# A change to a kernel

A Trainium2 kernel in Tile. Each change is traced through the code before it is run; then its result is given, and at the end why.

## The inputs

From the reference program:

~~~python
D_MODEL = 1024
BATCH = 1
SEQ = 1024
DEPTH = 2
GRID_W = 64
CTX_LEN = 256
Q_BLOCK = 128
ROPE_THETA = 10000.0
EPS = 1e-6
N_MOD = 6
MLA_HEADS = 8
MLA_NOPE = 64
MLA_ROPE = 32
MLA_V = 64
MLA_Q_RANK = 384
MLA_KV_RANK = 256
POOL_WINDOWS = (2, 4, 8, 16)
POOL_WIDTH = 512
POOL_GROUP = POOL_WIDTH // len(POOL_WINDOWS)
MIX0_IN = MLA_Q_RANK + MLA_KV_RANK + MLA_ROPE + POOL_WIDTH
MIX0_OUT = MLA_HEADS * MLA_V + POOL_WIDTH
GQA_HEADS = 8
GQA_KV_HEADS = 2
GQA_HEAD_DIM = 128
GQA_GROUP = GQA_HEADS // GQA_KV_HEADS
GQA_Q_W = GQA_HEADS * GQA_HEAD_DIM
GQA_KV_W = GQA_KV_HEADS * GQA_HEAD_DIM
D_FF = 2816
CONV_W = 3
N_EVEN = (DEPTH + 1) // 2
N_ODD = DEPTH // 2
kernel_name = 'hybrid_mla_pool_gqa_convffn_dit'
_drawn_inputs = setup_inputs
def setup_inputs(seed: int = 0) -> dict:
    key = jax.random.key(seed)
    ks = iter(jax.random.split(key, 32))
    D = D_MODEL
    def normal(shape, scale=1.0):
        return jax.random.normal(next(ks), shape, jnp.float32) * scale
    def gain(shape):
        return 1.0 + 0.05 * normal(shape)
    return {
        'x': normal((BATCH, SEQ, D)),
        'c': normal((BATCH, D)),
        'ctx': normal((BATCH, CTX_LEN, D)),
        'c_ctx': normal((D,)),
        'w_mod': normal((DEPTH, D, N_MOD * D), D ** -0.5),
        'b_mod': normal((DEPTH, N_MOD * D), 0.02),
        'mix0_w_in': normal((N_EVEN, D, MIX0_IN), D ** -0.5),
        'mla_g_q': gain((N_EVEN, MLA_Q_RANK)),
        'mla_w_uq': normal((N_EVEN, MLA_Q_RANK, MLA_HEADS * (MLA_NOPE + MLA_ROPE)), MLA_Q_RANK ** -0.5),
        'mla_g_kv': gain((N_EVEN, MLA_KV_RANK)),
        'mla_w_uk': normal((N_EVEN, MLA_KV_RANK, MLA_HEADS * MLA_NOPE), MLA_KV_RANK ** -0.5),
        'mla_w_uv': normal((N_EVEN, MLA_KV_RANK, MLA_HEADS * MLA_V), MLA_KV_RANK ** -0.5),
        'pool_w': normal((N_EVEN, len(POOL_WINDOWS), POOL_GROUP, POOL_GROUP), POOL_GROUP ** -0.5),
        'pool_scale': gain((N_EVEN, POOL_WIDTH)),
        'mix0_w_out': normal((N_EVEN, MIX0_OUT, D), MIX0_OUT ** -0.5),
        'gqa_w_in': normal((N_ODD, D, GQA_Q_W + 2 * GQA_KV_W), D ** -0.5),
        'gqa_g_q': gain((N_ODD, GQA_HEAD_DIM)),
        'gqa_g_k': gain((N_ODD, GQA_HEAD_DIM)),
        'gqa_w_out': normal((N_ODD, GQA_Q_W, D), GQA_Q_W ** -0.5),
        'ffn_w_up': normal((DEPTH, D, 2 * D_FF), D ** -0.5),
        'ffn_conv_w': normal((DEPTH, CONV_W, D_FF), CONV_W ** -0.5),
        'ffn_conv_b': normal((DEPTH, D_FF), 0.02),
        'ffn_w_down': normal((DEPTH, D_FF, D), D_FF ** -0.5),
        'g_final': gain((D,)),
    }
def setup_inputs(seed=0):
    import zlib
    import numpy as np
    out = dict(_drawn_inputs(seed))
    spreads = {}
    factors = {'ctx': 3.414,
     'mla_g_q': 8.0,
     'mla_g_kv': 5.288,
     'gqa_g_q': 8.0,
     'gqa_g_k': 8.0,
     'ffn_conv_b': 5.111}
    for name, (base, spread) in spreads.items():
        noise = np.random.default_rng([zlib.crc32(name.encode()), seed]).standard_normal(out[name].shape)
        drawn = base * np.exp(spread * noise) if base else spread * noise
        out[name] = __import__('jax').numpy.asarray(drawn.astype(out[name].dtype))
    for name, factor in factors.items():
        out[name] = (out[name] * factor).astype(out[name].dtype)
    return out
~~~

## The kernel

This version passes the check below. Parts that the changes do not touch are left out, as marked.

~~~python
from itertools import cycle, repeat
import numpy as np
import concourse.bass as bass
import concourse.tile as tile
from concourse import mybir
F32 = mybir.dt.float32
F32R = mybir.dt.float32r
BF16 = mybir.dt.bfloat16
AF = mybir.ActivationFunctionType
ALU = mybir.AluOpType
AX = mybir.AxisListType
PSUM = bass.MemoryType.PSUM
# ... lines 13 to 27 left out
ENGINES = {mybir.EngineType.PE, mybir.EngineType.DVE, mybir.EngineType.Activation, mybir.EngineType.Pool}
CH = {0: (0, 512), 1: (512, 512), 2: (1024, 256)}
# ... lines 30 to 32 left out
def f32(ap):
    return ap.bitcast(F32)
def backbone(tc, a):
    nc = tc.nc
    V, S, P, PE, dma = nc.vector, nc.scalar, nc.gpsimd, nc.tensor, nc.sync
    live = []
    def pool(name, bufs, side, space=None):
# ... lines 40 to 44 left out
        live.append(cm)
# ... lines 46 to 49 left out
    def mm3(out, pairs, first=True, last=True):
        n = 3 * len(pairs)
        i = 0
        for (wh, wl), (xh, xl) in pairs:
            for w, x in ((wh, xh), (wh, xl), (wl, xh)):
                PE.matmul(out, w, x, start=first and i == 0, stop=last and i == n - 1)
# ... lines 56 to 70 left out
    wpool, _ = pool("w", 1, "left")
    def wload(src, n=1024, p=None, tag="w", bufs=2, halves=True):
        p = p or wpool
        raw = wpool.tile([128, 1024], F32, name="raw", tag="raw", bufs=2)
        dma.dma_start(raw[:, :n], src)
        def split(act=False, later=False, small=None):
            hi, lo = [p.tile([128, 1024], F32R, name=f"w{z}", tag=tag + z if halves else tag, bufs=bufs) for z in "hl"]
            if small is not None:
                small += small_split(hi, lo, raw, n)
                return hi, lo
            def low(eng=V):
                eng.tensor_sub(lo[:, :n], raw[:, :n], f32(hi[:, :n]))
                return hi, lo
            if act:
                S.copy(hi[:, :n], raw[:, :n])
            else:
                P.tensor_scalar(out=hi[:, :n], in0=raw[:, :n], scalar1=1.0, scalar2=0.0, op0=ALU.mult, op1=ALU.add)
            return low if later else low()
        return split
# ... lines 90 to 95 left out
    def wsplit(src, n=1024, **kw):
        return wload(src, n, **kw)()
    def wk(w, k, m0=0, m1=128):
        return tuple(x[:, k * 128 + m0 : k * 128 + m1] for x in w)
    class Tmp:
        def __init__(self, p, **bufs):
            self.p, self.bufs, self.turn = p, bufs, {}
        def also(self, p, *tags):
            self.turn = {t: [p] + [self.p] * self.bufs[t] for t in tags}
        def __call__(self, tag, n, dt=F32):
# ... lines 106 to 108 left out
            if tag in self.turn:
                p = self.turn[tag].pop(0)
                self.turn[tag].append(p)
# ... lines 112 to 114 left out
        def pair(self, n):
            return self("hi", n, F32R), self("lo", n, F32R)
    def newton(v, ss, n, width, tmp, dst):
        S.activation(v, ss, AF.Identity, scale=1.0 / width, bias=epst[:, 0:1])
        ln = tmp("y", n)
        S.activation(ln, v, AF.Ln)
        S.activation(dst, ln, AF.Exp, scale=-0.5)
# ... lines 122 to 126 left out
    def add_squares(xs, n, tmp, eng=None, acc=None):
        for j, x in enumerate(xs):
# ... lines 129 to 136 left out
    def squares(xs, n, tmp, eng=None, acc=None):
        acc = add_squares(xs, n, tmp, eng, acc)
        hi, lo = tmp.pair(n)
        S.copy(hi, acc)
        V.tensor_sub(lo, acc, f32(hi))
        return acc, hi, lo
    def total(sq, n, psb):
        _, hi, lo = sq
        bank = psb("ss")[:, :n]
        PE.matmul(bank, ones, hi, start=True, stop=False)
        PE.matmul(bank, ones, lo, start=False, stop=True)
# ... lines 148 to 156 left out
    def modulate(xs, r, n, m, first, tmp, dsts):
        for k, (x, dst) in enumerate(zip(xs, dsts)):
            for f in modulate1(k, x, r, n, m, first, tmp, dst):
                f()
    def modulate1(k, x, r, n, m, first, tmp, dst, pool=True, tag=None):
        even = k % 2 == 0 or not pool
        hi, lo = dst
# ... lines 164 to 166 left out
        def scale():
            t.append(tmp(tag or ("y" if even else "z"), n))
# ... lines 169 to 173 left out
        def high():
            if even:
                S.activation(hi, t[0], AF.Identity, bias=sh)
            else:
                S.copy(hi, t[0])
# ... lines 179 to 195 left out
    def load_silc(tile_of):
        sil = []
        for w in (0, 1):
            sil.append(tile_of(f"silc{w}"))
            dma.dma_start(sil[w], d_sil[w].partition_broadcast(128))
        return sil
    def mod_load(l, n, k, wm=None):
        if wm is None:
            wm = wpool.tile([128, D], F32, name="wm", tag="raw", bufs=2)
        dma.dma_start(wm, a["wmod"][l, n * 8 + k])
        return wm
    def mod_cols(l, n, k, whos, wm=None, spare="y"):
        i = n * 8 + k
        wm = wm or mod_load(l, n, k)
        for j, w in enumerate(whos):
# ... lines 211 to 224 left out
    def raw_of(mt, c):
        c0, n = CH[c]
        if mt > 6:
            if (mt, "row") not in raws:
                raws[mt, "row"] = row(1, name="raw")
# ... lines 230 to 247 left out
    def alloc_h(p, c, bufs):
        n = CH[c][1]
# ... lines 250 to 260 left out
    tmp = Tmp(xp, x=2, y=2, z=2, hi=2, lo=2, r=2, mrow=1)
# ... lines 262 to 264 left out
    def getw(i, **kw):
        if i < len(order) and order[i] not in win:
            win[order[i]] = wload(a["win0"][order[i]], **kw)
    def split(mt):
        if mt in win and callable(win[mt]):
            win[mt] = win[mt](mt not in (4, 5, 6))
    prows = {}
    def evac(mt, c, b):
        if mt < 4 and mt not in prows:
            prow = prows[mt] = row(0, name="prow")
            V.memset(prow[:, 0:PADL], 0.0)
            V.memset(prow[:, PADL + NLAT : PADC], 0.0)
            V.memset(prow[:, PADC + NCTX : PADW], 0.0)
        c0, n = CH[c]
        if mt < 4:
            o = PADL + c0 if c < 2 else PADC
            S.copy(prows[mt][:, o : o + n], b)
        elif mt < 9:
            S.copy(raw_of(mt, c), b)
        else:
            return rope_eo(b[0:32], b[32:64], c, lambda i, z: d_kr[z, 16 * i : 16 * i + 16, c0 : c0 + n], 32, 16)
    def mm_part(mt, c):
        b = psb()[:, : CH[c][1]]
        mm3(b, [(wk(win[mt], k), H[c][k]) for k in range(8)])
        return b
    def part(mt, c):
        evac(mt, c, mm_part(mt, c))
    def load_x(c):
        c0, n = CH[c]
        xin[c] = []
        for k in range(8):
            if k % 2 == 0:
                if c == 2:
                    t2 = xp.tile([128, 512], F32, name="xin", tag="xin", bufs=4)
                    dma.dma_start(t2, a["xc"][:, k : k + 2, :])
                elif c == 0 or k < 4:
                    t2 = row(k // 2 % 2, name="xin")
            if c == 1 and k > 3:
                xin[c].append(hp.tile([128, 512], F32, name="xin", tag="h", bufs=40))
                dma.dma_start(xin[c][k], a["xl"][k, :, c0 : c0 + n])
                continue
            t = t2[:, k % 2 * n : k % 2 * n + n]
            if c < 2:
                dma.dma_start(t, a["xl"][k, :, c0 : c0 + n])
            xin[c].append(t)
    def load_mod(n, half):
        res = []
        for k in range(8):
            res.append(hp.tile([128, 512], F32, name="wn", tag="h", bufs=40))
            dma.dma_start(res[-1], a["wmodn"][n, half, k])
        return res
    def mod_rows(ws):
        b = psb("mod")[:2]
        for k in range(8):
            PE.matmul(b, scol[:, k, :], ws[k], start=k == 0, stop=k == 7)
        t = tmp("mrow", 512)[:2]
        S.copy(t, b)
        return t
    def mod_turn(n, half, t, one):
        b = psb("turn")
        for m in range(4):
            PE.transpose(b[:, 2 * m : 2 * m + 2], t[:, m * 128 : m * 128 + 128], ident[:2, :2])
        i = n * 8 + half * 4
        b = b[:, :8].rearrange("p (m w) -> p m w", w=2)
        for w in (0, 1):
            V.scalar_tensor_tensor(out=mod[0, w][:, i : i + 4], in0=b[:, :, w], scalar=one, in1=bmod[:, 0, i : i + 4], op0=ALU.add, op1=ALU.add)
# ... lines 331 to 333 left out
    def shifted(c, ks):
        n, m = CH[c][1], mod[0, c // 2]
# ... lines 336 to 347 left out
    scol = cpool.tile([128, 8, 2], F32, name="scol")
    dma.dma_start(scol, a["ccol"])
    srow = wpool.tile([128, 1024], F32, name="srow", tag="raw", bufs=2)[:2]
    dma.dma_start(srow, a["cvec"])
    S.activation(scol, scol, AF.Silu)
# ... lines 353 to 356 left out
    dma.dma_start(ident, a["ident"])
    dma.dma_start(bmod, a["bmod"])
    g10 = load_mod(1, 0)
    dma.dma_start(d_sil, srow)
    getw(0)
    getw(1)
# ... lines 363 to 369 left out
    mod_turn(0, 0, t0, 0.0)
    mod_turn(1, 0, t1, 1.0)
    shifted(0, range(4))
    split(4)
    split(5)
    getw(2, p=xp, tag="w", bufs=1)
    load_x(2)
    load_x(1)
    for t, nm in ((cols, "cols"), (convw, "convw")):
        dma.dma_start(t, a[nm])
    def parts(mts, c, ks, banks):
        for k in ks:
            for mt in mts:
                if mt not in banks:
                    banks[mt] = psb()[:, : CH[c][1]]
                mm3(banks[mt], [(wk(win[mt], k), H[c][k])], first=k == 0, last=k == 7)
        if ks[-1] == 7:
            for mt in mts:
                evac(mt, c, banks[mt])
    t0 = mod_rows(g01)
    bk = {}
    parts((4, 5), 0, range(4), bk)
    mod_turn(0, 1, t0, 0.0)
    split(6)
# ... lines 394 to 399 left out
    parts((6,), 0, range(4), bk)
    mod_turn(1, 1, t1, 1.0)
# ... lines 402 to 405 left out
    parts((4, 5, 6), 0, range(4, 6), bk)
# ... lines 407 to 409 left out
    parts((4, 5, 6), 0, range(6, 8), bk)
# ... lines 411 to 415 left out
    parts((4, 5, 6), 2, range(8), {})
    parts((4, 5, 6), 1, range(8), {})
# ... lines 418 to 421 left out
    tmp = Tmp(tp, x=3, y=2, hi=2, lo=2, r=1)
    edge = tp.tile([128, 4, 16], F32, name="edge")
    dma.dma_start(edge, a["edge"])
    rt = tp.tile([128, 2, NLAT], F32, name="rt")
    dma.dma_start(rt, a["rt"])
# ... lines 427 to 430 left out
    ph = tp.tile([128, 512], F32R, name="ph")
    pl = tp.tile([128, 512], F32R, name="pl")
    class LowRank:
        def __init__(self, mts, width, gcol, c):
            self.mts, self.width, self.gcol, self.c, self.n = mts, width, gcol, c, CH[c][1]
            self.xs = [raw_of(mt, c) for mt in mts]
            self.sq = squares(self.xs, self.n, tmp, V)
        def sum(self):
            self.ss = total(self.sq, self.n, psb)
        def root(self):
            self.r = tmp("r", self.n)
            self.rest = newton(self.sq[0], self.ss, self.n, self.width, tmp, self.r)
        def apply(self):
            self.rest()
            parts = low_of(self.mts, self.c)
            for i, (x, (hi, lo)) in enumerate(zip(self.xs, parts)):
                V.scalar_tensor_tensor(out=x, in0=x, scalar=cols[:, self.gcol + i : self.gcol + i + 1], in1=self.r, op0=ALU.mult, op1=ALU.mult)
                S.copy(hi, x)
            for x, (hi, lo) in zip(self.xs, parts):
                V.tensor_sub(lo, x, f32(hi))
    def rope_eo(e, o, c, dst, rows, keep, eng=P):
        c0, n = CH[c]
        if c < 2:
            cs, sn = rt[:rows, 0, c0 : c0 + n], rt[:rows, 1, c0 : c0 + n]
            res = []
            for x, y, op in ((e, o, ALU.subtract), (o, e, ALU.add)):
                r, r2 = tmp("x", n)[:rows], tmp("y", n)[:rows]
                V.tensor_mul(r, x, cs)
                V.tensor_mul(r2, y, sn)
                eng.tensor_tensor(out=r, in0=r, in1=r2, op=op)
                res.append(r)
        else:
            res = [e, o]
        def rest():
            ps = [[t[:rows] for t in tmp.pair(n)] for _ in res]
            for r, (hi, _) in zip(res, ps):
                S.copy(hi, r)
            for i, (r, (hi, lo)) in enumerate(zip(res, ps)):
                V.tensor_sub(lo, r, f32(hi))
                dma.dma_start(dst(i, 0), f32(hi[:keep]))
                dma.dma_start(dst(i, 1), f32(lo[:keep]))
        return rest
    class PoolOut:
        def __init__(self, g):
            self.g, self.x, self.b = g, {}, {}
# ... lines 476 to 482 stand in the diff
            self.b[c] = psb()[:, : CH[c][1]]
            mm3(self.b[c], [(wk((ph, pl), self.g), self.x[c])])
# ... lines 485 to 491 stand in the diff
            dma.dma_start(d_po[self.g, 1, :, c0 : c0 + n], f32(lo))
    wqk = {}
    def qk(j, bank):
        res = []
        for x, (src, k0, nk) in enumerate(((Q, 0, 3), (KV, 3, 2))):
            for c in (2, 0, 1):
                def piece(x=x, src=src, k0=k0, nk=nk, c=c):
                    c0, n = CH[c]
                    b = bank()[:, :n]
                    mm3(b, [(wk(wqk[j], k0 + k), low[src[k], c]) for k in range(nk)])
                    parts = []
                    for i in (0, 1):
                        hi, lo = [t[0:64, c0 : c0 + n] for t in heads[(2 * j + i) % 3][x]]
                        parts.append((b[i * 64 : i * 64 + 64, :], hi, lo))
                    for r, hi, _ in parts:
                        S.copy(hi, r)
                    for r, hi, lo in parts:
                        V.tensor_sub(lo, r, f32(hi))
                    if x == 0 and c == 2:
                        for i in (0, 1):
                            h = 2 * j + i
                            for z, t in enumerate(heads[h % 3][x]):
                                dma.dma_start(f32(t[64:80, :]), d_qr[z, h * 16 : h * 16 + 16, :])
                                dma.dma_start(f32(t[80:96, :]), d_qr[2 + z, h * 16 : h * 16 + 16, :])
                res.append(piece)
        return res
    def window(mt):
        prow = prows[mt]
        wd = WINDOWS[mt]
        cur, step = prow, 1
        while step < wd:
            h0 = 1 if step == 1 else step // 2
            nxt = row(1, name="psum")
            if step == 1:
                P.tensor_add(nxt[:, 1:PADW], prow[:, 0 : PADW - 1], prow[:, 1:PADW])
                lo_, hi_ = 1, PADW
            else:
                P.tensor_add(nxt[:, lo_ + h0 : hi_ - h0], cur[:, lo_ : hi_ - 2 * h0], cur[:, lo_ + 2 * h0 : hi_])
                lo_, hi_ = lo_ + h0, hi_ - h0
            cur, step = nxt, step * 2
        def rest():
            for s0, n in ((PADL, NLAT), (PADC, NCTX)):
                V.tensor_mul(cur[:, s0 : s0 + 8], cur[:, s0 : s0 + 8], edge[:, mt, 0:8])
                V.tensor_mul(cur[:, s0 + n - 8 : s0 + n], cur[:, s0 + n - 8 : s0 + n], edge[:, mt, 8:16])
                V.scalar_tensor_tensor(
                    out=prow[:, s0 : s0 + n], in0=cur[:, s0 : s0 + n], scalar=1.0 / wd, in1=prow[:, s0 : s0 + n],
                    op0=ALU.mult, op1=ALU.subtract,
                )
# ... lines 540 to 555 stand in the diff
    def bg():
        if loaded:
            loaded.pop(0)()
        if jobs:
            j = jobs.pop(0)
            wm = mod_load(*j, tp.tile([128, D], F32, name="wm", tag="wm", bufs=1))
            loaded.append(lambda: mod_cols(*j, (0, 1), wm))
    in_order = tc.manual_schedule(engines=ENGINES)
    in_order.__enter__()
    getw(3)
    split(7)
    getw(4)
# ... lines 568 to 620 stand in the diff
            stream.pop(0)()
    fs = {}
    def eo(c):
        c0, n = CH[c]
        xs = [low[mt, c] for mt in Q]
        e, o = psb()[:, :n], psb()[:, :n]
        mm3(e, [(wk(weo, k), xs[k]) for k in range(3)])
        mm3(o, [(wk(weo, 3 + k), xs[k]) for k in range(3)])
# ... lines 629 to 647 stand in the diff
    weo = weo(True)
    bg()
    part(2, 2)
# ... lines 651 to 714 stand in the diff
    heads = {i: [[kqp.tile([128, T], F32R, name=f"{x}{i}{z}") for z in "hl"] for x in "qk"] for i in (2, 0, 1)}
    for _, k in heads.values():
        for z in (0, 1):
# ... lines 718 to 744 stand in the diff
    in_order.__exit__(None, None, None)
    close_tp()
    close_modp()
    ap, close_ap = pool("att0", 1, "right")
    vt = [ap.tile([128, 8, 128], F32R, name=f"v{t}") for t in range(10)]
    d_al = tc.dram_tile([3, 128, T], F32, name="d_al")
    class Attn:
        def __init__(self, p, psp, half, prob):
            self.p, self.ps, self.half, self.prob = p, psp, half, prob
            self.now, self.exps, self.early, self.units, self.late, self.fill = 0, [], [], [], [], []
        def bank(self, tag="S"):
            return self.ps.tile([128, 512], F32, name=tag, tag=tag, bufs={"S": 4, "T": 3}[tag])
        def slot(self, scores=None):
            self.now += 1
            todo = scores() if scores else ()
            early, self.early = self.early, []
            for f in early:
                f()
            if self.exps and self.exps[0][0] < self.now:
                _, n, f = self.exps.pop(0)
                f()
                if n < 512 and self.exps and self.exps[0][0] < self.now and self.exps[0][1] < 512:
                    self.exps.pop(0)[2]()
            for f in todo:
                f()
            first = self.units.pop(0)[1]() if self.units and self.units[0][0]() else None
            if len(self.late) >= LATE or (first is None and self.late):
                self.late.pop(0)()
            if first:
                self.late.append(first)
            if self.fill:
                self.fill.pop(0)()
# ... lines 777 to 779 left out
        def stage(self, qat, kh, kl, q0, lat, sc, *weigh):
            plan = [[(0, 0)], [(0, 512)], [(0, 1024), (1, 1024)], [(1, 0)], [(1, 512)]] if lat else [[(0, 1024), (1, 1024)]]
            rows = [self.Row(self, i, 3 if lat else 1, *sc(i)) for i in (0, 1)]
            if not lat:
                pc = wpool.tile([128, 1024], F32, name="pc", tag="raw", bufs=2)
                for i in (0, 1):
                    rows[i].p = pc[:, i * NCTX : i * NCTX + NCTX]
            for pieces in plan:
                def scores(pieces=pieces):
                    t = self.bank()
                    todo = []
                    for n, (i, kc) in enumerate(pieces):
# ... lines 792 to 794 left out
                        PE.matmul(o, qh, kh[:, ks], start=True, stop=False)
                        PE.matmul(o, qh, kl[:, ks], start=False, stop=False)
                        PE.matmul(o, ql, kh[:, ks], start=False, stop=True)
                        todo.append(lambda r=rows[i], o=o, kc=kc: r.piece(o, kc))
# ... lines 799 to 801 left out
        class Row:
            def __init__(self, at, i, n, scale, neg):
                self.at, self.i, self.n, self.scale, self.neg = at, i, n, scale, neg
                self.parts, self.ready = [], None
# ... lines 806 to 808 left out
            def piece(self, s, kc):
                mx, n, at = self.mx, self.n, self.at
                j = len(self.parts)
                self.parts.append((s, kc))
# ... lines 813 to 821 left out
                parts = self.parts if self.i == 0 else sorted(self.parts, key=lambda x: x[0].shape[-1])
                for j, (s, kc) in enumerate(parts):
                    at.exps.append((at.now, s.shape[-1], lambda s=s, kc=kc, j=j: self.exp(s, kc, j)))
            def exp(self, s, kc, j):
# ... lines 826 to 829 left out
                if j == self.n - 1:
                    self.at.early.append(self.normalise)
# ... lines 832 to 838 left out
        def weigh(self, rows, kts, pv, done):
# ... lines 840 to 843 left out
            for u in range(0, n, 2):
                def first(u=u):
                    tb = self.bank("T")
                    for j in (0, 1):
                        for i in (0, 1):
                            c = (u + j) * 128
                            PE.transpose(tb[:, (2 * j + i) * 128 : (2 * j + i) * 128 + 128], rows[i].p[:, c : c + 128], ident)
                    hi, lo = self.half("th"), self.half("tl")
                    S.copy(hi, tb)
                    V.tensor_sub(lo, tb, f32(hi))
                    def second():
                        if u == 0:
                            out.append(self.ps.tile([128, 256], F32, name="pv", tag="pv", bufs=1))
                        for j in (0, 1):
# ... lines 858 to 860 left out
                            for x, (st, mv) in enumerate(ops):
                                PE.matmul(out[0], st, mv, start=(u + j == 0 and x == 0), stop=(u + j == n - 1 and x == len(ops) - 1))
# ... lines 863 to 865 left out
                self.units.append((ready, first))
    def vpart(t, bank):
        t0 = t % 4 * 128
        b = bank()
        mm3(b, [(tuple(x[:, t0 : t0 + 128] for x in low[KV[k], t // 4]), tuple(x[:, k * 512 : k * 512 + 512] for x in wv)) for k in range(2)])
        b4 = b.rearrange("p (h d) -> p h d", d=64)
        his = [vt[t][:, par::2, par * 64 : par * 64 + 64] for par in (0, 1)]
        for par in (0, 1):
            S.copy(his[par], b4[:, par::2, :])
# ... lines 875 to 883 left out
    def prob():
        ring.append(ring.pop(0))
        return ring[-1][:, :T]
    HB = 40
    class Ring:
        def __init__(self):
            self.pools = [(cqp, "low", 25)]
            self.turn = {"h": cycle([0] * 25 + [1] * 15), "q": repeat(0)}
            self.turn.update((n, repeat(0)) for n in ("qh", "ql", "r", "th", "tl", "vo"))
            self.turn.update((n, iter([1] * 7 + [0] * 9)) for n in ("oh", "ol"))
        def tile(self, shape, dt, name, tag, bufs):
            p, tag, n = self.pools[next(self.turn[name])]
            return p.tile(shape, dt, name=name, tag=tag, bufs=n)
# ... lines 897 to 900 left out
    at.fill += [lambda t=t: vpart(t, lambda: at.bank("T")) for t in range(NV, 10)]
    A = {}
    def operand(c, k):
        hi, lo = A[c][k]
        src = f32(lo) if k < 3 else al[:, CH[c][0] : CH[c][0] + CH[c][1]]
        if k < 3:
            dma.dma_start(src, d_al[k, :, CH[c][0] : CH[c][0] + CH[c][1]])
        return small_split(hi, lo, src, CH[c][1])
    def operands(c):
        c0, n = CH[c]
        A[c] = alloc_h(hp, c, HB)
        for k in range(4, 8):
            for z, t in enumerate(A[c][k]):
                dma.dma_start(f32(t), d_po[k - 4, z, :, c0 : c0 + n])
        return [f for k in range(3) for f in operand(c, k)]
    class Out:
        def __init__(self, l, ws, groups, ops, ks):
            self.l, self.ws, self.ops, self.ks = l, ws, ops, ks
            self.jobs = [(cs, mt) for cs in groups for mt in range(8)]
            self.w, self.b = {}, {}
        def load(self, i):
            if i < len(self.jobs):
                self.w[i] = wload(self.ws[self.jobs[i][1]])
        def split(self, i, act=False, **kw):
            if i < len(self.jobs):
                self.w[i] = self.w[i](act, **kw)
        def some(self, i, c, bank, u, n):
            if u == 0:
                self.b[i, c] = bank()[:, : CH[c][1]]
            mm3(self.b[i, c], [(wk(self.w[i], k), self.ops[c][k]) for k in self.ks[u : u + n]], first=u == 0, last=u + n == 8)
        def product(self, i):
            for c in self.jobs[i][0]:
                self.some(i, c, psb, 0, 8)
# ... lines 934 to 938 left out
    for h in range(8):
        j, i = h // 2, h % 2
        if i == 0:
            if j < 3:
                wqk[j + 1] = wload(a["wqk"][j + 1], 640)
                at.fill += [lambda: None] * 4
                wqk[j + 1] = wqk[j + 1](small=at.fill)
            else:
                out0.load(0)
                at.fill += [lambda: None] * 4
                out0.split(0, small=at.fill)
        elif j < 3:
            at.fill += qk(j + 1, lambda: at.bank("T"))
        else:
            out0.load(1)
            out0.split(1, small=at.fill)
        def pv(t, h=h):
            return (vt[t][:, h, :],)
        def done(q0, last, i=i, j=j):
            def f(out):
                d0, s0 = i * 64, 64 - i * 64
                t = ap.tile([128, 256], F32, name="vo", tag="vo", bufs=1)
                S.copy(t, out)
# ... lines 962 to 964 left out
                if last and i == 1 and j < 3:
                    dma.dma_start(d_al[j], al[:, :T])
                    if j == 2:
                        at.fill += operands(0) + operands(2)
                if i == 1 and j == 3 and q0 in (256, 1024):
                    at.fill[:0] = [lambda fs=operand(q0 // 512, 3): [f() for f in fs]]
# ... lines 971 to 979 left out
    at.fill[:0] = [lambda i=i, c=c, u=u: out0.some(i, c, at.bank, u, 2) for i in (0, 1) for c in (0, 2) for u in (0, 2, 4, 6)]
    at.flush()
    while at.fill:
        at.fill.pop(0)()
# ... lines 984 to 989 left out
    for k in range(8):
        dma.dma_start(xl[k], a["xl"][k])
        if k == 0:
            dma.dma_start(xc, a["xc"])
    out0.load(2)
    hp2, _ = pool("h", 1, "left")
    hp.pools.append((hp2, "h", 15))
    keep, close_keep = pool("keep", 1, "right")
    silc = load_silc(lambda name: keep.tile([128, D], F32, name=name, tag="wx", bufs=2))
    def xs_of(c):
        c0, n = CH[c]
# ... lines 1001 to 1004 left out
    def project(ws, groups, ops, l, first, ks):
        jobs = [(g, mt) for g in range(len(groups)) for mt in range(8)]
        got = {0: first}
        def get(i):
            if i < len(jobs) and i not in got:
                got[i] = wsplit(ws[jobs[i][1]])
        for i, (g, mt) in enumerate(jobs):
            for q, c in enumerate(groups[g]):
                n = CH[c][1]
# ... lines 1014 to 1022 left out
    tmp = Tmp(np_, x=3, y=2, z=1, hi=1, lo=1)
    H = {}
    KS = (0, 2, 1, 4, 3, 6, 5, 7)
    class Norm:
        def __init__(self, l, c, first):
            self.c, self.n, self.first, self.i, self.fresh, self.late = c, CH[c][1], first, 0, {}, []
            self.m = mod[l, 1 if c == 2 else 0]
        def add(self, eng=None, tile_of=None, lag=False):
# ... lines 1031 to 1035 left out
            else:
                sq = (tile_of or tmp)("y", self.n)
                S.activation(sq, x, AF.Square)
                self.late.append(lambda e=eng or (V if self.i > 5 else P): e.tensor_add(self.acc, self.acc, sq))
# ... lines 1040 to 1042 left out
        def flush(self):
            while self.late:
                self.late.pop()()
        def split(self):
            self.flush()
            self.sq = (self.acc,) + tmp.pair(self.n)
            S.copy(self.sq[1], self.acc)
            V.tensor_sub(self.sq[2], self.acc, f32(self.sq[1]))
        def total(self):
            self.ss = total(self.sq, self.n, psb)
        def root(self):
            self.r = tmp("r", self.n)
            self.rest = newton(self.acc, self.ss, self.n, D, tmp, self.r)
# ... lines 1056 to 1060 left out
        def quick(self):
            s = {f"{x}{k}": f for k in range(8) for x, f in zip("abc", self.mod(k, k in (1, 3)))}
            for x in "a1 a0 b0 a2 c0 b2 a4 c2 b1 b4 a6 c4 c1 a3 b6 a5 c6 b5 a7 c5 b7 b3 c7 c3".split():
                s[x]()
        def mods(self, between=(), pool=True, ks=range(8), tags=(None,)):
            between = list(between)
            a, b, c = zip(*[self.mod(k, pool, None if pool and k % 2 else tags[k // 2 % len(tags)]) for k in ks])
            if not pool:
                for k in range(len(ks) + 1):
                    if between:
                        between.pop(0)()
# ... lines 1072 to 1075 left out
            for f in plan:
                if f:
                    f()
                elif between:
                    between.pop(0)()
            for f in between:
                f()
    def normed(l, c, first):
        H[c] = alloc_h(hp, c, HB)
        n = CH[c][1]
        modulate(xs_of(c), norm(xs_of(c), n, tmp, psb), n, mod[l, 1 if c == 2 else 0], first, tmp, H[c])
    def ffn(l, chunks, mods, start, finish):
# ... lines 1088 to 1092 left out
        def load(f, s):
            if f < NF and (f, s) not in W:
                W[f, s] = wload(a["wup"][l, 2 * f + s])
        def up(f, s):
            load(f, s)
# ... lines 1098 to 1104 left out
        def ahead(c):
            early[c] = psb("g")[:, : CH[c][1]]
            mm3(early[c], [(wk(W[1, 0], k), H[c][k]) for k in range(8)])
        def load_ahead():
            W[1, 0] = wload(a["wup"][l, 2], p=dp, tag="dn")
        for f in range(NF):
# ... lines 1111 to 1115 left out
            us, ts = {}, {}
            gs = {}
            def gate(c, ks=range(8)):
                n = CH[c][1]
                if f == 1 and c in early:
                    S.copy(g[:, G0[c] : G0[c] + n], early[c])
# ... lines 1122 to 1129 left out
                S.copy(g[:, G0[c] : G0[c] + n], b)
            def upper(c):
                n = CH[c][1]
                us[c] = psb("u")[:, :n]
                mm3(us[c], [(wk(W[f, 1], k), H[c][k]) for k in range(8)])
            def conv(c):
                n, o = CH[c][1], G0[c]
# ... lines 1137 to 1142 left out
                ts[c] = t2
            def mix(c):
                c0, n = CH[c]
                if c not in ts:
                    conv(c)
                s = fp.tile([128, 512], F32, name="s", tag="t", bufs=1)[:, :n]
                V.tensor_mul(s, ts[c], us[c])
                hi, lo = (x[:, c0 : c0 + n] for x in acts[f])
                S.copy(hi, s)
                V.tensor_sub(lo, s, f32(hi))
            def product(c, d, c0=None, n=None, b=None):
                if n is None:
                    c0, n = CH[c]
                b = psb("d")[:, :n] if b is None else b
                mm3(b, [(wk(W[e, 2], d), tuple(x[:, c0 : c0 + n] for x in acts[e])) for e in (f - 1, f)])
                def update():
                    x = xc[:, d, :] if c == 2 else xl[d][:, c0 : c0 + n]
                    m = mod[l, 1 if c == 2 else 0]
                    V.scalar_tensor_tensor(out=x, in0=b, scalar=m[:, 40 + d : 41 + d], in1=x, op0=ALU.mult, op1=ALU.add)
                return update
            if f == 0:
                start(gate, upper, conv, mix, lambda: down(f), load, up, mods, lambda: dp.tile([128, D], F32, name="wm", tag="dnh", bufs=2), load_ahead, ahead)
                continue
            if f == NF - 1:
                finish(gate, upper, conv, mix, lambda: down(f), product, lambda _, n: fp.tile([128, 1284], F32, name="sq", tag="g", bufs=2)[:, :n])
                break
            if 2 in chunks:
                gate(0); up(f + 1, 0); gate(2); upper(0); upper(2); mix(2)
                down(f)
                for _ in range(4 if f % 2 == 0 else EXTRA if f == 1 else 0):
                    if mods:
                        mod_cols(*mods.pop(0))
# ... lines 1175 to 1179 left out
            for _ in range(0 if f % 2 else 4):
                if mods:
                    mod_cols(*mods.pop(0))
            if f % 2 == 1:
                for c in chunks:
                    for d in range(8):
                        product(c, d)()
# ... lines 1187 to 1191 left out
    def windows(o, ends):
        def window(i, pair=None, *fs):
            if i < 15:
                o.split(i + 1, True, later=True)
            o.load(i + 2)
            if i > 8:
                o.update(i - 1, 1)
            if pair:
                n, k = pair
                (a, b, c), (a1, b1, c1) = n.mod(k, tag="hi" if k % 4 else "lo"), n.mod(k + 1)
# ... lines 1202 to 1204 left out
            while ends:
                ends.pop(0)()
            if pair:
                a1()
                b()
                ends.extend((b1, c, c1))
# ... lines 1211 to 1213 left out
    def start0(gate, upper, conv, mix, down, load, up, mods, wm_tile, *_):
# ... lines 1215 to 1217 left out
        todo = [(0, 4, k, (0, 1)) for k in range(8)] + [mods.pop(0) for _ in range(3)]
        def mod_next():
            if wms:
                mod_cols(*wms.pop(0), "hi")
            while todo and len(wms) < 2:
                j = todo.pop(0)
                wms.append((*j, mod_load(*j[:3], wm_tile())))
# ... lines 1225 to 1228 left out
        for i in range(8):
            if i == 0:
                o.split(2, True)
                o.load(3)
                o.product(2)
            if i > 2:
                o.product(i)
                o.split(i + 1, True)
                o.load(i + 2)
            if i == 1:
                o.split(3, True)
                o.load(4)
# ... lines 1241 to 1244 left out
            for _ in range(4 if i > 2 else 0):
                if lasts:
                    lasts.pop(0)()
            for _ in range((0, 1, 2, 2, 2, 2, 0, 0)[i]):
                mod_next()
        n0.split()
# ... lines 1251 to 1255 left out
        n0.root()
        n2.split()
# ... lines 1258 to 1263 left out
        n2.root()
        ends.append(n2.rest)
# ... lines 1266 to 1272 left out
        ):
            o.product(i)
            window(i, *fs)
            if i > 12:
                load(0, i - 13)
        o.product(15)
# ... lines 1279 to 1283 left out
        n1.split()
# ... lines 1285 to 1288 left out
        n1.root()
# ... lines 1290 to 1293 left out
        load(1, 0)
# ... lines 1295 to 1299 left out
        load(1, 1)
# ... lines 1301 to 1304 left out
        for _ in range(5 - EXTRA):
            mod_cols(*mods.pop(0))
        regions[-1].__exit__(None, None, None)
    def finish0(gate, upper, conv, mix, down, product, spare):
        regions.append(tc.manual_schedule(engines=ENGINES))
# ... lines 1310 to 1314 left out
        wx["k"] = wload(a["win1"][8], p=keep, tag="wx", halves=False)
# ... lines 1316 to 1320 left out
        wx["v0"] = wload(a["wv1"][0])
# ... lines 1322 to 1324 left out
        wx["v1"] = wload(a["wv1"][1])
        upper(2)
        for d in range(8):
            product(0, d)()
# ... lines 1329 to 1334 left out
        n0.split()
# ... lines 1336 to 1338 left out
        for d in range(0, 8, 2):
            b = psb("d")
            ups2 += [product(2, d + i, b=b[:, i * 256 : i * 256 + 256]) for i in (0, 1)]
# ... lines 1342 to 1344 left out
        n0.root()
# ... lines 1346 to 1349 left out
        ups = [product(1, d) for d in range(8)]
        add = lambda: n2.add(V, lag=True)
        n0.mods([lambda f=f: (f(), add()) for f in ups], tags=("hi", "lo"))
        n2.split()
# ... lines 1354 to 1359 left out
            v = vp.tile([128, 512], F32R, name=f"v1{t}", tag={4: "hi", 5: "lo", 6: "y", 7: "z"}.get(t, f"v{t}"))
# ... lines 1361 to 1367 left out
    dma.dma_start(rc, a["rc"])
    dma.dma_start(rs, a["rs"])
    k1 = [[row(g, F32R, f"k1{g}{h}") for h in "hl"] for g in (0, 1)]
    qtiles = {}
    def q_of(h, c):
        c0, n = CH[c]
# ... lines 1374 to 1384 left out
    def rope1(b, c, gcol, dst, n):
        c0 = CH[c][0]
        t = tmp("y", n)
        V.scalar_tensor_tensor(out=t, in0=b, scalar=cols[:, gcol : gcol + 1], in1=rc[:, c0 : c0 + n], op0=ALU.mult, op1=ALU.mult)
# ... lines 1389 to 1398 left out
    def getw():
        if loads:
            i = loads.pop(0)
            win[i] = wload(a["wv1"][int(i[1])] if isinstance(i, str) else a["win1"][i])
    def split(eng=P):
        i = wnext.pop(0)
        win[i] = win[i](True, True)(eng)
        getw()
    def product(mt, c, ks=range(8), b=None):
        if b is None:
            b = psb("qk")[:, : CH[c][1]]
        mm3(b, [(wk(win[mt], k), H[c][k]) for k in ks], first=ks[0] == 0, last=ks[-1] == 7)
        return b
    class Key:
        def __init__(self, g, c, b):
            self.g, self.c, self.b, self.n = g, c, b, CH[c][1]
# ... lines 1415 to 1423 left out
        def rest(self):
            c0, n = CH[self.c]
# ... lines 1426 to 1431 left out
            S.copy(k1[self.g][0][:, c0 : c0 + n], t)
        def end(self):
            c0, n = CH[self.c]
            hi, lo = (x[:, c0 : c0 + n] for x in k1[self.g])
            V.tensor_sub(lo, self.t, f32(hi))
    ssq = {}
    class Query:
        def __init__(self, h, c, b):
            self.h, self.c, self.b = h, c, b
            sq, (hi, lo) = tmp("y", 512), tmp.pair(512)
            S.activation(sq, b, AF.Square)
            S.copy(hi, sq)
            V.tensor_sub(lo, sq, f32(hi))
            self.sq = hi, lo
        def stat(self):
# ... lines 1447 to 1450 left out
            for z, x in enumerate(self.sq):
                PE.matmul(ssq[i], st, x, start=h % 4 == 0 and z == 0, stop=h % 4 == 3 and z == 1)
# ... lines 1453 to 1459 left out
        def end(self):
            if self.h % 4 == 3:
                later.append((now + 1, lambda bank=psb: scales(self.h // 4, self.c, self.r, bank)))
    wv = wx["v0"], wx["v1"]
    def values(ts, ks, banks, bank=lambda: psb("v")):
        c = ts[0] // 4
        for k in ks:
            for t in ts:
                if t not in banks:
                    banks[t] = bank()[:, :256]
                t0 = t * 128 - CH[c][0]
                mm3(banks[t], [(tuple(x[:, t0 : t0 + 128] for x in H[c][k]), tuple(x[:, (k % 4) * 256 : (k % 4) * 256 + 256] for x in wv[k // 4]))], first=k == 0, last=k == 7)
    def keep_values(ts, banks):
        for t in ts:
            hi, lo = v1_of(t)
            S.copy(hi, banks[t])
            V.tensor_sub(lo, banks[t], f32(hi))
    def roots(g, c):
        r = f32(half("r")) if g else tmp("r", 512)
        return r, newton(tmp("x", 512), ssq.pop((g, c)), 512, 128, tmp, r)
    def scales(g, c, r, bank):
        b = bank()
        for i in range(4):
            PE.transpose(b[:, i * 128 : i * 128 + 128], r[:, i * 128 : i * 128 + 128], ident)
# ... lines 1484 to 1491 left out
    def splits():
        nonlocal due
        for _ in range(due):
            split()
        due = 0
    def step(between=lambda: None):
        nonlocal old
        mt, c, b = pending.pop(0)
# ... lines 1500 to 1510 left out
    n2.root()
    n2.rest()
    n2.mods([lambda: n1.add(P)] * 8, pool=False, tags=("hi", "lo"))
    pending.append((8, 0, product(8, 0)))
    values((8, 9), range(8), bv)
    getw()
    getw()
    split(V)
    keep_values(range(4), bv)
    n1.split()
    split()
    jobs = [(8, 2), (9, 0), (9, 2), (0, 0), (8, 1), (9, 1)] + [(0, 1)] + [(h, c) for h in range(1, 8) for c in (0, 1)]
    for now, (mt, c) in enumerate(jobs):
        u = 2 if now in AGAIN else 4
        b = product(mt, c, range(u))
        if now > START:
            step(splits)
        if now in AGAIN:
            product(mt, c, range(2, 6), b)
            step()
            u = 6
        product(mt, c, range(u, 8), b)
        pending.append((mt, c, b))
        if now == 0:
            keep_values((8, 9), bv)
            n1.total()
            n1.root()
# ... lines 1538 to 1540 left out
        while later and later[0][0] < now:
            later.pop(0)[1]()
    splits()
    wv = [win["V0"], win["V1"]]
# ... lines 1545 to 1547 left out
    for c in (0, 1):
        hi, lo = q0s[c]
        S.copy(hi, q_of(0, c))
# ... lines 1551 to 1566 left out
    def qsplit(h):
        qs[h] = [wpool.tile([128, NLAT], F32R, name=f"q{z}", tag=f"w{z}", bufs=2) for z in "hl"]
# ... lines 1569 to 1577 left out
    at.fill += [lambda t=t: vfill(t) for t in (6, 7)]
    at.fill += [lambda f=f: f(lambda: at.bank("T")) for _, f in later]
    for h in range(8):
        g = h // 4
        for q0 in (0, 256, 512, 768):
            if q0 == 512:
                if h < 7:
                    at.fill += qsplit(h + 1)
                else:
                    out1.load(0)
# ... lines 1588 to 1666 left out
    tmp = Tmp(np_, x=3, y=2, z=1, hi=2, lo=2, r=2)
    def finish1(gate, upper, conv, mix, down, product, spare):
        regions.append(tc.manual_schedule(engines=ENGINES | {mybir.EngineType.SP}))
# ... lines 1670 to 1680 left out
        class Piece:
# ... lines 1682 to 1696 left out
            def split(self):
                self.flush()
                self.hi, self.lo = tmp.pair(self.n)
                S.copy(self.hi, self.acc)
                V.tensor_sub(self.lo, self.acc, f32(self.hi))
            def root(self):
                self.r = tmp("r", self.n)
                self.rest = newton(self.acc, total((None, self.hi, self.lo), self.n, psb), self.n, D, tmp, self.r)
# ... lines 1705 to 1707 left out
            def out(self, k):
                x = self.xs[k]
                if k in self.scaled:
                    P.tensor_mul(x, x, self.r)
                else:
                    V.scalar_tensor_tensor(out=x, in0=x, scalar=cols[:, GFIN + k : GFIN + k + 1], in1=self.r, op0=ALU.mult, op1=ALU.mult)
                dma.dma_start(a["y"][k, :, self.c0 : self.c0 + self.n], x)
# ... lines 1715 to 1718 left out
        turn = [1, 3, 5, 7, 4, 6]
# ... lines 1720 to 1823 left out
~~~

## The check

Each version is built for the chip and then run in the instruction-level simulator with its race detector on. The run must end, and the outputs must be finite and agree with the reference within bounds. A version can fail by a data race, a semaphore race, a deadlock, NaN or inf, wrong values, a read of memory that it has not written, or a refusal by the build. The simulator fills memory that was never written with NaN and refuses most reads of bytes that still belong to an earlier tile. Tile gives a tile its slot at its first write; tiles of one tag take their slots in the order in which the code first writes them, while other ready work may be reordered; a deadlock over slots is found when the kernel is built.

## Change 1, to the kernel above

~~~diff
--- before.py
+++ after.py
@@ -476,7 +476,7 @@
         def parts(self, c):
             o = PADL + CH[c][0] if c < 2 else PADC
             x = prows[self.g][:, o : o + CH[c][1]]
-            hi, lo = self.x[c] = tmp.pair(CH[c][1])
+            hi, lo = self.x[c] = tmp.pair(CH[c][1]) if c < 2 else (tmp("x", CH[c][1], F32R), tmp("y", CH[c][1], F32R))
             S.copy(hi, x)
             V.tensor_sub(lo, x, f32(hi))
         def product(self, c):
@@ -485,7 +485,7 @@
         def out(self, c):
             c0, n = CH[c]
             sc = cols[:, PSC + self.g : PSC + self.g + 1]
-            hi, lo = tmp.pair(n)
+            hi, lo = tmp("x", n), tmp("y", n)
             S.activation(hi, self.b[c], AF.Identity, scale=sc)
             V.scalar_tensor_tensor(out=lo, in0=self.b[c], scalar=sc, in1=f32(hi), op0=ALU.mult, op1=ALU.subtract)
             dma.dma_start(d_po[self.g, 0, :, c0 : c0 + n], f32(hi))
@@ -540,16 +540,22 @@
         return rest
     def mod_stream(n):
         b = [psb("mod")[:2] for _ in (0, 1)]
+        ws = {}
+        def load(k):
+            if k < 8:
+                ws[k] = wpool.tile([128, 1024], F32, name="wn", tag="raw", bufs=2)
+                dma.dma_start(ws[k], a["wmodg"][n, k])
         def step(k):
-            w = wpool.tile([128, 1024], F32, name="wn", tag="raw", bufs=2)
-            dma.dma_start(w, a["wmodg"][n, k])
             for h in (0, 1):
-                PE.matmul(b[h], scol[:, k, :], w[:, h * 512 : h * 512 + 512], start=k == 0, stop=k == 7)
+                PE.matmul(b[h], scol[:, k, :], ws[k][:, h * 512 : h * 512 + 512], start=k == 0, stop=k == 7)
+            load(k + 1)
         def end():
+            ts = []
             for h in (0, 1):
-                t = tmp("y", 512)[:2]
-                S.copy(t, b[h])
-                mod_turn(2 + n, h, t, 0.0)
+                ts.append(tmp("y", 512)[:2])
+                S.copy(ts[h], b[h])
+            return lambda: [mod_turn(2 + n, h, t, 0.0) for h, t in enumerate(ts)]
+        load(0)
         return [lambda k=k: step(k) for k in range(8)] + [end]
     jobs = [(0, 3, k) for k in range(8)]
     loaded = []
@@ -568,53 +574,50 @@
     k0 = LowRank(KV, 256, GKV, 0)
     k2 = LowRank(KV, 256, GKV, 2)
     part(7, 0)
+    split(8)
+    getw(5)
+    b = mm_part(7, 2)
     k0.sum()
     k2.sum()
     k0.root()
-    split(8)
+    evac(7, 2, b)
     k1 = LowRank(KV, 256, GKV, 1)
-    b = mm_part(7, 2)
-    getw(5)
+    b = mm_part(7, 1)
     k0.apply()
-    evac(7, 2, b)
     k2.root()
-    b = mm_part(7, 1)
-    k1.sum()
     bg()
     k2.apply()
-    k1.root()
     evac(7, 1, b)
     praw = wpool.tile([128, 1024], F32, name="raw", tag="raw", bufs=2)
     dma.dma_start(praw[:, :512], a["pw"])
     part(8, 0)
+    k1.sum()
+    k1.root()
     split(9)
-    k1.apply()
     q0 = LowRank(Q, 384, GQ, 0)
     part(8, 2)
+    k1.apply()
     q2 = LowRank(Q, 384, GQ, 2)
     b = mm_part(8, 1)
     getw(6)
+    evac(8, 1, b)
+    S.copy(ph, praw[:, :512])
+    V.tensor_sub(pl, praw[:, :512], f32(ph))
+    b0 = mm_part(9, 0)
     q0.sum()
     q2.sum()
     q0.root()
-    evac(8, 1, b)
-    S.copy(ph, praw[:, :512])
-    V.tensor_sub(pl, praw[:, :512], f32(ph))
     q1 = LowRank(Q, 384, GQ, 1)
-    b0 = mm_part(9, 0)
+    split(3)
+    b2 = mm_part(9, 2)
     q0.apply()
     q2.root()
+    getw(7)
+    b1 = mm_part(9, 1)
+    q2.apply()
     q1.sum()
-    b2 = mm_part(9, 2)
-    split(3)
-    q2.apply()
     q1.root()
-    getw(7)
     f0 = evac(9, 0, b0)
-    b1 = mm_part(9, 1)
-    q1.apply()
-    f2 = evac(9, 2, b2)
-    f0()
     stream = mod_stream(0)
     def steps(n=1):
         for _ in range(n):
@@ -629,19 +632,23 @@
         fs[c] = rope_eo(e, o, c, lambda i, z: d_qr[2 * i + z, :, c0 : c0 + n], 128, 128, V)
     po = {g: PoolOut(g) for g in range(4)}
     b = mm_part(3, 0)
-    f2()
+    q1.apply()
+    f2 = evac(9, 2, b2)
+    f0()
     split(2)
-    f1 = evac(9, 1, b1)
     evac(3, 0, b)
     b = mm_part(3, 2)
     steps()
+    f2()
+    f1 = evac(9, 1, b1)
+    evac(3, 2, b)
+    b = mm_part(3, 1)
     f1()
-    evac(3, 2, b)
-    bg()
-    part(3, 1)
+    evac(3, 1, b)
     w3 = window(3)
     steps()
     weo = wload(a["weo"], 768)
+    bg()
     bg()
     part(2, 0)
     steps()
@@ -651,64 +658,64 @@
     steps()
     part(2, 1)
     getw(8)
+    w3()
     w2 = window(2)
     steps()
+    eo(0)
+    split(1)
     bg()
-    eo(0)
-    w3()
-    split(1)
-    po[3].parts(0)
+    eo(2)
     fs[0]()
     steps()
-    eo(2)
+    po[3].parts(0)
+    eo(1)
     fs[2]()
-    eo(1)
-    getw(9)
     steps()
     fs[1]()
     po[3].parts(2)
+    getw(9)
     b = mm_part(1, 0)
-    po[3].product(0)
     po[3].parts(1)
-    po[3].product(2)
+    bg()
     evac(1, 0, b)
     steps()
+    b = mm_part(1, 2)
+    po[3].product(0)
+    po[3].product(2)
+    evac(1, 2, b)
+    split(0)
+    turn = stream.pop(0)()
+    b = mm_part(1, 1)
+    w2()
+    po[3].product(1)
     po[3].out(0)
-    b = mm_part(1, 2)
-    split(0)
-    po[3].product(1)
-    evac(1, 2, b)
-    bg()
     po[3].out(2)
-    w2()
-    b = mm_part(1, 1)
-    po[3].out(1)
+    wqk[0] = wload(a["wqk"][0], 640)
     evac(1, 1, b)
     w1 = window(1)
-    wqk[0] = wload(a["wqk"][0], 640)
-    po[2].parts(0)
-    po[2].parts(2)
-    steps()
+    turn()
+    for c in (0, 2, 1):
+        po[2].parts(c)
     b = mm_part(0, 0)
-    po[2].product(0)
-    po[2].parts(1)
-    po[2].product(2)
+    po[3].out(1)
     evac(0, 0, b)
     bg()
+    b = mm_part(0, 2)
+    po[2].product(0)
+    po[2].product(2)
+    evac(0, 2, b)
+    wqk[0] = wqk[0](True)
+    wv = wload(a["wuv"])
     po[2].out(0)
-    wqk[0] = wqk[0](True)
-    b = mm_part(0, 2)
+    po[2].out(2)
+    b = mm_part(0, 1)
     po[2].product(1)
-    evac(0, 2, b)
-    wv = wload(a["wuv"])
-    po[2].out(2)
     w1()
-    b = mm_part(0, 1)
     evac(0, 1, b)
     w0 = window(0)
-    po[2].out(1)
     po[1].parts(0)
     po[1].parts(2)
+    po[2].out(1)
     bg()
     close_hp()
     kqp, close_kqp = pool("kq", 1, "left")
@@ -718,27 +725,27 @@
             dma.dma_start(f32(k[z][64:96, :]), d_kr[z])
     fill = qk(0, psb)
     fill.pop(0)()
+    po[1].parts(1)
     fill.pop(0)()
     wv = wv(True)
     po[1].product(0)
-    po[1].parts(1)
     po[1].product(2)
+    fill.pop(0)()
+    w0()
+    po[1].product(1)
     po[1].out(0)
+    po[1].out(2)
     fill.pop(0)()
-    po[1].product(1)
-    po[1].out(2)
-    w0()
-    bg()
-    fill.pop(0)()
-    po[1].out(1)
     po[0].parts(0)
     po[0].parts(2)
+    po[1].out(1)
     fill.pop(0)()
+    bg()
+    po[0].parts(1)
     po[0].product(0)
-    po[0].parts(1)
     po[0].product(2)
+    fill.pop(0)()
     po[0].out(0)
-    fill.pop(0)()
     po[0].product(1)
     po[0].out(2)
     po[0].out(1)
~~~

### Trace

1. Hunks in order.
- `parts`: chunk 2 takes tags `x`,`y` (F32R) instead of `hi`,`lo`.
- `out`: takes `x`,`y` in F32 instead of a pair.
- `mod_stream`: prefetches `wn` (tag `raw`, 2 slots) one step ahead, and `end` returns a closure that makes the two `mod_turn` calls later.
- LowRank section: `sum`, `root`, `apply`, `evac` and `split` calls move later or earlier; banks b0, b2, b1 live longer.
- Pool-branch section: `f0`, `f1`, `f2`, `w3`, `eo`, `parts`, `product`, `out`, `bg` are reordered, and `turn` is split off.
- Tail: `fill` pieces, `w0` and the group 1 and 0 calls are reordered.

2. Do the stream entries still add up? The list holds 8 steps plus `end`. `steps()` calls: after `mm_part(3, 2)`, after `window(3)`, after `part(2, 0)`, after `part(2, 2)`, after `window(2)`, after `fs[0]()`, after `fs[2]()`, after `evac(1, 0, b)`. That is eight, so `stream.pop(0)()` runs `end` and `turn` is its lambda. `ws[k]` is written by `load(0)` at creation or by `load(k + 1)` at the end of the previous step; `load(8)` is skipped. Every read has its writer.

3. `bg` count: one job load first, eight `mod_cols` after. Calls: after `k2.root()`, two before `part(2, 0)`, after `weo(True)`, after `split(1)`, after `po[3].parts(1)`, after `evac(0, 0, b)`, before `close_hp()`, after the fifth `fill.pop`. Nine, as before. The doubled `bg` reuses tag `wm` with one slot: the second load waits only for `mod_cols` calls issued earlier.

4. Can the prefetch exhaust the two `raw` slots? By `getw` index: item 5 and `praw` coexist; `split(9)` comes before `getw(6)`; `praw` is released by `ph`/`pl`; `split(3)` precedes `getw(7)`. Then `getw(7)`'s tile and wn0 share the slots, and `split(2)` precedes step 0, which loads wn1. Middle: wn2 and `weo` are live; step 2 frees wn2 for wn3; `weo(True)` frees the other before step 3 loads wn4. `getw(8)` sits with wn4, step 4 frees wn4 for wn5, `split(1)` follows. Last: `getw(9)` sits with wn7, step 7 loads nothing, `split(0)` frees its tile, then `wqk[0]`, then `wv`. Each third tile waits on a reader earlier in the code (`order` is not printed, but it does not change this count).

5. Split weights, two slots per tag. `split(9)` needs 7 finished: `mm_part(7, 1)` is earlier. `split(3)` needs `mm_part(8, 1)`: earlier. `split(2)` needs `mm_part(9, 1)`: earlier. `weo(True)` needs `mm_part(3, 1)`; `split(1)` needs `part(2, 1)`; `split(0)` needs `eo(1)`; `wqk[0](True)` needs `mm_part(1, 1)`; `wv(True)` needs `mm_part(0, 1)`. All precede.

6. LowRank order. Tag `r` has one slot: k0.apply precedes k2.root, k2.apply precedes k1.root, k1.apply precedes q0.root, q0.apply precedes q2.root, q2.apply precedes q1.root. `q0 = LowRank(...)` now falls between k1.root and k1.apply; could the held statistics starve it? The same interleaving stood in the passing order as `k1 = LowRank` between k0.root and k0.apply, with one more accumulator live, and the `hi`/`lo` pair of k1 is freed by `k1.sum()` earlier. Inputs: `evac(8, 1, b)` precedes q1, `part(8, 2)` precedes q2, `evac(7, 1, b)` precedes q1. The bodies of `newton`'s tail and `add_squares` are left out.

7. Rotary pieces: `f0` holds two `x` beside q1's accumulator, three in all, until `q1.apply()` and `f0()`. `f2` holds only bank b2. `f1` allocates after `f0()`, and each `rest` pair waits on output DMAs, whose queue SP is not in `ENGINES`.

8. `po[3].parts(0)` holds one `hi`/`lo` pair across `fs[2]()` and `fs[1]()`, each of which wants two. Is the second copy stuck? `S.copy(hi1)` waits for hi0's subtract on VectorE and its DMA; neither follows hi1. It serialises but advances. `parts(1)` then takes the second pair. Chunk 2 uses `x`,`y`, freed by `po[3].product(2)`, ahead of `end`.

9. The riskiest spot: `end` fills both `y` slots with `ts`, and before `turn()` come `out(0)` and `out(2)`, each needing a `y` on VectorE. `out(0)`'s lo waits for the h = 0 transposes in `turn()`. Does TensorE reach them? Before them stand `mm_part(1, 1)` and `po[3].product(1)`, whose inputs come from earlier work. The transposes need `S.copy(ts[h], b[h])`, which precedes the `out` activations on ScalarE. Then `out(2)`'s lo waits for the h = 1 transposes, while the h = 0 `scalar_tensor_tensor` in `mod_turn` stands behind `out(2)` on VectorE. So both turn banks must be live together. If "turn" had one bank of its own, this would be a cycle.

10. Banks there: the three po[3] outputs, `mm_part(1, 1)`, two turn banks: six; the mod pair is released by its copies. `psb`'s definition is left out. `psb` is called here with the names mod, turn and ss and with the default, and plain `psb()` calls already hold several at once, so one shared tag is the natural reading; six then fit in eight. The step closes on that reading, not on a printed line.

11. Elsewhere banks: eo(2) and eo(1) live with the mod pair make six; b0, b2, b1 with a sum bank make four. Both fit on the same reading.

12. Later groups: po[2] holds two pairs plus one `x`,`y`; `po[3].out(1)` uses a further `x`,`y`, freed by DMA. `bg`'s `y` spare has the second slot. po[1] and po[0] repeat this. `w3`, `w2`, `w1`, `w0` each precede `parts` of their group, so `prow` is final when read, and each `w` call precedes the next window. `fill` is popped six times. `f32(hi)` on an F32 tile is a bitcast to the same type; the matmul operands stay F32R.

13. Values: only order and buffers change; `mod_turn` writes the same columns, before anything shown reads them. No fault is found. The riskiest access is `out`'s `y` while `ts` waits for `turn()`; `PE.transpose` in `mod_turn`, reached without any VectorE result from `out`, closes it, provided two turn banks exist. The forecast is a pass, with a slot deadlock as the remaining risk.

Verdict before the run: it passes the check (chance of passing: 80 in 100).

### Result

The version passed the check.

## Why change 1 passed

A near version read memory that it had not written, or went out of bounds:

~~~text
RuntimeError: Attempt to read data for sbuf tensor mod0_65 (id: 13) accessed memory that's uninitialized
~~~

From that version to this one:

~~~diff
--- before.py
+++ after.py
@@ -649,4 +649,5 @@
     steps()
     weo = wload(a["weo"], 768)
+    bg()
     bg()
     part(2, 0)
~~~

The change moves three of the nine `bg()` calls, and at least nine had to remain. `jobs` has eight entries. `bg` first runs what `loaded` holds, then pops and loads the next job, so the first call only loads and the eighth `mod_cols` needs a ninth call.

This version makes nine: after `k2.root()`, two before `part(2, 0)`, after `weo = weo(True)`, after `split(1)`, after `po[3].parts(1)`, after `evac(0, 0, b)`, before `close_hp()`, and after the fifth `fill.pop(0)()`. The order before the change also made nine.

The near version lacks one of the pair before `part(2, 0)`. Its eight calls load all eight jobs but run seven `mod_cols`. The job `(0, 3, 7)` stays in `loaded`, so column `n * 8 + k` = 31 of layer 0's modulation tiles is not written. The message names `mod0_65` as uninitialized. The reader is likely the modulation of layer 0's second norm; those lines are left out. The added `bg()` is the whole difference.

The rule comes from code and message: a one-behind pipeline whose first call only loads needs one call more than it has jobs, if nothing else finishes the last one, and in this kernel a modulation column no call writes is refused when read.

On a chip. No chip run of this version is shown, and a pass in the simulator leaves that open.

The trace in hindsight. Step 3 decided it: nine calls, one load first, eight `mod_cols`; recounted, it holds, though the trace took step 9 for the riskiest place. Step 13 is wrong that "only order and buffers change": `out` now writes `hi` and `lo` to F32 tiles where `tmp.pair` gave F32R, so any rounding by the F32R write of `hi`, on which the other splits in this code rest, is gone from what goes to `d_po`; the pass shows only that the outputs stayed within the bounds. In step 9, "both turn banks must be live together" is not established: `out(2)`'s `y` might instead take the slot that `out(0)`'s `lo` frees after its DMA. Step 10 rests on the unprinted `psb`; steps 6, 7 and 12 partly on the left-out bodies of `newton`, `add_squares` and `mod_cols`. The pass settles that the order builds and that no slot cycle arises in it; the layout of the PSUM tags stays unshown.

To carry over. When calls to a load-ahead helper such as `bg` are moved, count them against its job list: one whose first call only loads, and that finishes the previous job before loading the next, needs one call more than there are jobs if nothing else finishes the last one, or the last result is never written.
